# A change to a kernel

A Trainium2 kernel in raw Bass. Each change is traced through the code before it is run; then its result is given, and at the end why.

## The inputs

From the reference program:

~~~python
D_MODEL = 1024
BATCH = 1
SEQ = 512
DEPTH = 1
DEC_BATCH = 8
DEC_SEQ = 1
PAST_LEN = 512
PAGE_SIZE = 128
SSD_HEADS = 16
SSD_HEAD_DIM = 64
SSD_WIDTH = SSD_HEADS * SSD_HEAD_DIM
SSD_GROUPS = 2
SSD_STATE = 128
SSD_CONV = 4
SSD_CONV_DIM = SSD_WIDTH + 2 * SSD_GROUPS * SSD_STATE
SSD_CHUNK = 128
SC_WIDTH = 512
SC_CONV = 3
SB_HEADS = 8
SB_HEAD_DIM = 64
SB_WIDTH = SB_HEADS * SB_HEAD_DIM
SB_BLOCK = 128
SB_BIAS_INIT = -6.0
N_BRANCHES = 3
D_FF = 2816
EPS = 1e-6
IN_SPLITS = (N_BRANCHES * D_MODEL, SSD_WIDTH, SSD_CONV_DIM, SSD_HEADS,
             SC_WIDTH, SC_WIDTH, SC_WIDTH, SB_WIDTH, SB_WIDTH, SB_WIDTH)
IN_COLS = sum(IN_SPLITS)
kernel_name = "hybrid_ssd_shortconv_stickbreaking_macaron_step"
~~~

The reference program's inputs, by name, type and shape:

~~~text
x_prompt: float32 [1, 512, 1024]
x_sample: float32 [8, 1, 1024]
cache_sb_k: float32 [1, 40, 128, 8, 64]
cache_sb_v: float32 [1, 40, 128, 8, 64]
page_table: int32 [8, 4]
state_ssd: float32 [1, 8, 16, 64, 128]
state_ssd_conv: float32 [1, 8, 3, 1536]
state_sc_conv: float32 [1, 8, 2, 512]
ffn1_norm: float32 [1, 1024]
ffn1_w_gate: float32 [1, 1024, 2816]
ffn1_w_up: float32 [1, 1024, 2816]
ffn1_w_down: float32 [1, 2816, 1024]
mix_norm: float32 [1, 1024]
w_in: float32 [1, 1024, 8720]
gate_bias: float32 [1, 3072]
ssd_conv_w: float32 [1, 4, 1536]
ssd_conv_b: float32 [1, 1536]
ssd_dt_bias: float32 [1, 16]
ssd_a_log: float32 [1, 16]
ssd_d: float32 [1, 16]
ssd_norm: float32 [1, 1024]
sc_conv_w: float32 [1, 3, 512]
sb_q_norm: float32 [1, 64]
sb_k_norm: float32 [1, 64]
sb_logit_bias: float32 [1, 8]
w_proj_a: float32 [1, 1024, 1024]
w_proj_b: float32 [1, 512, 1024]
w_proj_c: float32 [1, 512, 1024]
w_out: float32 [1, 1024, 1024]
ffn2_norm: float32 [1, 1024]
ffn2_w_gate: float32 [1, 1024, 2816]
ffn2_w_up: float32 [1, 1024, 2816]
ffn2_w_down: float32 [1, 2816, 1024]
~~~

## The kernel

This version passes the check below. Parts that the changes do not touch are left out, as marked.

~~~python
from contextlib import ExitStack
import concourse.bass as bass
from concourse import mybir
F32 = mybir.dt.float32
F32R = mybir.dt.float32r
I32 = mybir.dt.int32
ALU = mybir.AluOpType
ACT = mybir.ActivationFunctionType
AX_X = mybir.AxisListType.X
ds = bass.ds
P = 128
D = 1024
NP = 512
NS = 8
T = NP + NS
HALF = T // 2
DT = D // P
D_FF = 2816
FT = D_FF // P
EPS = 1e-6
HD = 64
SB_HEADS = 8
SB_T = SB_HEADS * HD // P
PAGES = 4
SSD_HEADS = 16
SSD_T = SSD_HEADS * HD // P
GROUPS = 2
GT = SSD_T // GROUPS
CH = NP // P
XBC_T = SSD_T + 2 * GROUPS
SC_T = 4
# ... lines 32 to 51 left out
SLOTS = 4
# ... lines 53 to 55 left out
U_ATT, O_ATT = U_DT + 1, O_DT + 1
U_GATE, O_GATE = U_ATT + 8 * SB_T, O_ATT + 8 * SB_T
# ... lines 58 to 65 left out
SCORE_AT = [0, 512, 1024, 896]
SCORE_W = [512, 384, 256, 128]
# ... lines 68 to 72 left out
        self.sem, self.n = sem, n
    def now(self, i, k=0):
        return self.n * i + (self.n + k + 1)
    def before(self, i, k=0):
# ... lines 77 to 79 left out
        self.eng, self.sem, self.n, self.step = eng, sem, 0, 0
# ... lines 81 to 89 left out
def build(nc, ins, outs):
    ctx = ExitStack()
    with ctx:
        def sb(name, shape, dt=F32):
            return ctx.enter_context(nc.sbuf_tensor(name, shape, dt))
        def sem(name):
            return ctx.enter_context(nc.semaphore(name))
        ARENA = 128 * 1024
# ... lines 98 to 112 left out
        after = sb("after", [P, P])
# ... lines 114 to 125 left out
        ps = ctx.enter_context(nc.psum_tensor("ps", [P, 8, 512], F32))
        flat = ps[:, :, :].rearrange("p b c -> p (b c)")
        def plan(at, *tenants):
            made = []
            for name, shape, dt in tenants:
                size = 4
                for n in shape[1:]:
                    size *= n
                made.append(nc.alloc_sbuf_tensor_at(name, shape, dt, offset=arena_at + at))
                at += (size + 31) // 32 * 32
            assert at <= ARENA, (tenants[0][0], at, ARENA)
            return made + [at]
        x, after_x = plan(0, ("x", [P, DT, T], F32))
        hid_hi, hid_lo, _ = plan(after_x, ("hid_hi", [P, FT, T], F32R), ("hid_lo", [P, FT, T], F32R))
        m_hi, m_lo, y_hi, y_lo, _ = plan(ARENA - 4 * T * 48, ("m_hi", [P, DT, T], F32R), ("m_lo", [P, DT, T], F32R),
                                         ("y_hi", [P, 16, T], F32R), ("y_lo", [P, 16, T], F32R))
        part, _ = plan(ARENA - 4 * T * 40, ("part", [P, DT, T], F32))
        gates, end_gates = plan(after_x, ("gates", [P, GATE_SLOTS, T], F32))
        assert end_gates <= ARENA - 4 * T * 48
        zs, yc, yb, xb, qdec, dt_t, la_t, end_branch = plan(
# ... lines 146 to 148 left out
        ysq, ysum, _ = plan(4 * T * (SSD_T + SB_T + SC_T), ("ysq", [P, 2, T], F32), ("ysum", [P, GROUPS, T], F32))
        qr, kr, vr, qh, kh, v_tok, zb, lg, spl, strict, _ = plan(
            end_branch, ("qr", [P, T], F32), ("kr", [P, T], F32), ("vr", [P, T], F32), ("qh", [P, T], F32),
            ("kh", [P, T], F32), ("v_tok", [P, CH, P], F32), ("zb", [P, 2, SCORES], F32),
            ("lg", [P, 2, SCORES], F32), ("spl", [P, 2, SCORES], F32), ("strict", [P, P], F32))
        pages, q_row, qb, zd, lgd, spd, end_sample = plan(
# ... lines 155 to 161 stand in the diff
            ("dt_tok", [P, CH, SSD_HEADS], F32), ("la_tok", [P, CH, SSD_HEADS], F32),
            ("cs_tok", [P, CH, SSD_HEADS], F32), ("to_end", [P, CH, SSD_HEADS], F32),
            ("ch_dec", [P, CH, SSD_HEADS], F32), ("cs_t", [SSD_HEADS, T], F32),
            ("sprev", [P, XBC_T, 3, NS], F32), ("scprev", [P, SC_T, 2, NS], F32), ("cdec", [P, XBC_T, NS], F32),
            ("ctmp", [P, XBC_T, NS], F32), ("dtda", [P, SSD_T, 2, NS], F32), ("dtda_t", [SSD_HEADS, 2, NS], F32),
            ("xdd", [P, SSD_T, NS], F32), ("bc_row", [2 * GROUPS * NS, P], F32))
        (b_tok, cb, xd, xde, hin, gbuf, csc, state, stmp, outer, bb, cbb, ydec, scx, sctail, end_ssd) = plan(
            end_branch, ("b_tok", [P, GROUPS, CH, P], F32), ("cb", [P, GROUPS, NP], F32),
            ("xd", [P, 2, CH, P], F32), ("xde", [P, CH, P], F32),
            ("hin", [P, CH + 1, P], F32), ("gbuf", [P, 2, NP], F32), ("csc", [P, 2, NP], F32),
            ("state", [P, 2, NS, P], F32), ("stmp", [P, NS, P], F32), ("outer", [P, NS, P], F32), ("bb", [P, NS, P], F32),
            ("cbb", [P, NS, P], F32), ("ydec", [P, NS], F32), ("scx", [P, 2 + T], F32),
# ... lines 174 to 179 left out
        bc_kept = nc.dram_tensor("bc_kept", (2 * GROUPS * NS, P), F32, kind="Internal").ap()
        q_kept = nc.dram_tensor("q_kept", (SB_T * NS, P), F32, kind="Internal").ap()
        gates_kept = nc.dram_tensor("gates_kept", (P, GATES, T), F32, kind="Internal").ap()
        row_e, row_s, row_l = sq[0:SSD_HEADS, :], sumsq[0:SSD_HEADS, :], cs_t[:, :]
# ... lines 184 to 214 left out
        def signal(name, n):
            signals.append(Signal(sem(name), n))
            return signals[-1]
# ... lines 218 to 239 left out
        pages_used = signal("pages_used", SLOTS)
        kq_ready = signal("kq_ready", SLOTS)
        gate_kept = [sem("gate_kept0"), sem("gate_kept1")]
        spd_ready = sem("spd_ready")
        zd_ready = sem("zd_ready")
        lgd_ready = sem("lgd_ready")
# ... lines 246 to 251 stand in the diff
        b_turned = sem("b_turned")
        b_tok_ready = sem("b_tok_ready")
        cb_made = sem("cb_made")
        cb_ready = sem("cb_ready")
        yc_sampled = sem("yc_sampled")
        bc_turned = sem("bc_turned")
        bc_row_ready = sem("bc_row_ready")
        bc_row_kept = sem("bc_row_kept")
# ... lines 260 to 265 stand in the diff
        cdec_conved = sem("cdec_conved")
        xdd_ready = sem("xdd_ready")
        ssd_written = sem("ssd_written")
        conv_ready = signal("conv_ready", SLOTS)
        xs_ready = signal("xs_ready", SLOTS)
        xs_turned = signal("xs_turned", 2)
# ... lines 272 to 311 left out
        def round_unit(u0, step, kt):
            s, r = u0 % STAGES, u0 % SPLITS
            nc.scalar.wait_ge(w_landed[s], 16 * (u0 // STAGES + 1) + 16 // STAGES * step)
            nc.scalar.wait_ge(unit_done, u0 + 1 + step)
            nc.scalar.activation(w_hi[:, r, 0:kt, :], stage[:, s, 0:kt, :], ACT.Copy).then_inc(hi_ready, 1)
        def rest_unit(u0, step, kt):
            s, r = u0 % STAGES, u0 % SPLITS
            nc.vector.wait_ge(hi_ready, u0 + 1 + step)
            nc.vector.tensor_tensor(w_lo[:, r, 0:kt, :], stage[:, s, 0:kt, :], w_hi[:, r, 0:kt, :].bitcast(F32),
                                    ALU.subtract).then_inc(unit_split, 1)
        def multiply_unit(u0, step, o0, ostep, kt, rhs, start=True, stop=True, ready=None):
# ... lines 323 to 327 left out
            for k in range(kt):
# ... lines 329 to 331 left out
                for n, (wt, v) in enumerate(((w_hi, hi), (w_hi, lo), (w_lo, hi))):
                    for h in range(2):
                        mm = nc.tensor.matmul(out[:, h, :], wt[:, r, k, :], v[:, h * HALF:(h + 1) * HALF],
                                              start=start and k == 0 and n == 0,
                                              stop=stop and k == kt - 1 and n == 2)
            mm.then_inc(unit_done, 1)
        def evac_buffer(g):
            return (silu, prod)[g % 2]
        def take_gate(u0, o0, g, step=0):
            nc.vector.wait_ge(gate_kept[g % 2], 16 * (g // 2 + 1) + 8 * step)
            wait_unit(nc.vector, u0, step)
            nc.vector.tensor_tensor(halves(evac_buffer(g)[:, :]), acc(o0), halves(rstd[:, :]), ALU.mult
                                    ).then_inc(acc_read, 1)
        def keep_gate(o0, g, step=0):
            wait_output(nc.scalar, o0, step)
            nc.scalar.dma_start(gates_kept[:, ds(step + g, 1), :], evac_buffer(g)[:, :].unsqueeze(1)
                                ).then_inc(gate_kept[g % 2], 16)
# ... lines 349 to 370 left out
        def _(sp):
# ... lines 372 to 393 left out
            with sp.Fori(0, SB_T) as t:
                for j in range(8):
                    load_unit(U_ATT + j, 8 * t, w["w_in"][:, :, ds(t * w_in_step[j] + w_in_att[j], P)], DT)
                    if j == 5:
                        sp.wait_ge(qk_normed.sem, qk_normed.now(t, 1))
                        sp.dma_start(outs["k_t"][:, ds(t, 1), :], kh[:, :].unsqueeze(1)).then_inc(kv_written, 16)
                        sp.dma_start(outs["v_t"][:, ds(t, 1), :], vr[:, :].unsqueeze(1)).then_inc(kv_written, 16)
# ... lines 401 to 417 left out
            sp.wait_ge(yc_ready.sem, yc_ready.now(SB_T - 1))
            sp.dma_start(sprev[:, :, :, :], ins["ssd_prev"]).then_inc(conv_in, 16)
            sp.dma_start(scprev[:, :, :, :], ins["sc_prev"]).then_inc(conv_in, 16)
            sp.wait_ge(kv_written, 32 * SB_T + 32)
# ... lines 422 to 431 left out
            with sp.Fori(0, NS // SLOTS) as i:
                for b in range(SLOTS):
                    sp.wait_ge(pages_used.sem, pages_used.now(NS // SLOTS - 1, b))
                    sp.wait_ge(pvd_done.sem, pvd_done.before(i, b))
# ... lines 436 to 439 left out
            sp.wait_ge(pvd_done.sem, pvd_done.now(NS // SLOTS - 1, SLOTS - 1))
            def state_ap(dram, t):
                return dram[0, :, 2 * t:2 * t + 2].rearrange("b e p n -> (e p) b n")
            def load_state(t):
                k = t % 2
                if t >= 2:
                    sp.wait_ge(state_written[k], 16 * (t // 2))
                    sp.wait_ge(sample_done.sem, sample_done.now(0, t - 2))
                sp.dma_start(state[:, k, :, :], state_ap(ins["state_ssd"], t)).then_inc(state_landed[k], 16)
            def load_bc(g, k):
                rows = bc_kept[(GROUPS * k + g) * NS:(GROUPS * k + g + 1) * NS, :]
                sp.dma_start((bb, cbb)[k][:, :, :].rearrange("p b n -> p (b n)"),
                             rows.rearrange("b n -> (b n)").partition_broadcast(P)).then_inc(bc_landed[k], 16)
            def load_next(n):
                if n < 3 * SC_T:
                    load_sc(n)
# ... lines 456 to 464 stand in the diff
            sp.dma_start(outs["ssd_conv_s"][:, :, 0:2, :], sprev[:, :, 1:3, :]).then_inc(out_written, 16)
            sp.dma_start(outs["sc_conv_s"][:, :, 0, :], scprev[:, :, 1, :]).then_inc(out_written, 16)
            for t in range(SSD_T):
# ... lines 468 to 499 left out
        def _(act):
# ... lines 501 to 509 left out
            def inverse_rms(n):
# ... lines 511 to 515 left out
                nc.scalar.activation(rstd[:, :], rstd[:, :], ACT.Exp, scale=-0.5).then_inc(rstd_ready, 1)
            def ffn_a(n, u_a, o_a):
                def turn(a, i):
                    for j in range(4):
                        m = j // 2
                        h = 2 * i + (2 * a + m)
                        u, o = u_a + 4 * a + j, o_a + 4 * a + j
                        round_unit(u + 1, 4 * i, DT)
                        if a == 0 and j == 0:
                            inverse_rms(2 * (n - 1))
                            act.preload_act_table(ACT.Silu)
                        wait_output(act, o, 4 * i)
                        if j % 2 == 0:
                            nc.scalar.activation(silu[:, :], silu[:, :], ACT.Silu).then_inc(silu_ready, 1)
                        else:
                            nc.scalar.activation(hid_hi[:, ds(h, 1), :], prod[:, :].unsqueeze(1), ACT.Copy
                                                 ).then_inc(hid_hi_ready, 1)
# ... lines 533 to 555 left out
            with act.Fori(0, SB_T) as t:
                link.loop(t, 2 + 2 * 2 * 2)
                up = 8 * t
                def rms_inverse(k, dst):
# ... lines 560 to 562 left out
                    nc.scalar.activation(dst, dst, ACT.Exp, scale=-0.5).then_inc(qk_root.sem, 1)
# ... lines 564 to 570 left out
                def weights(e):
                    act.wait_ge(tail_taken.sem, tail_taken.now(t, e))
                    nc.scalar.activation(zb[:, e, :], zb[:, e, :], ACT.Exp).then_inc(w_exped.sem, 1)
# ... lines 574 to 588 left out
                round_unit(U_ATT + 7, up, DT)
                softplus_log(1)
                round_unit(U_ATT + 8, up, DT)
                weights(1)
            link.end(SB_T)
# ... lines 594 to 618 stand in the diff
            with act.Fori(0, NS // SLOTS) as i:
                for b in range(SLOTS):
                    pass_gate(G_PRE + b, SLOTS * i)
            act.wait_ge(zd_ready, 1)
            link(nc.scalar.activation(lgd[:, :, :, :], zd[:, :, :, :], ACT.Abs))
            link(nc.scalar.activation(lgd[:, :, :, :], lgd[:, :, :, :], ACT.Exp, scale=-1.0))
# ... lines 625 to 627 left out
            nc.scalar.activation(to_end[:, :, :], to_end[:, :, :], ACT.Exp).then_inc(prep_a, 1)
            nc.scalar.activation(ch_dec[:, :, :], flat[:, 7 * 512:7 * 512 + CH * SSD_HEADS].rearrange(
                "p (c h) -> p c h", c=CH), ACT.Exp).then_inc(prep_a, 1)
            keep_gate(O_GATE + G0_PREP, G0_PREP)
            act.wait_ge(wd_raw, 1)
            nc.scalar.activation(zd[:, :, :, :], zd[:, :, :, :], ACT.Exp).then_inc(wd_ready, 1)
# ... lines 634 to 640 left out
            def decays(t, e):
                act.wait_ge(seg_ready.sem, seg_ready.now(0, 2 * t + e))
                nc.scalar.activation(csc[:, e, :], ps[:, (6, 4)[e], :], ACT.Exp).then_inc(ecs_ready.sem, 1)
                nc.scalar.activation(gbuf[:, e, :], gbuf[:, e, :], ACT.Exp).then_inc(decay_ready.sem, 1)
# ... lines 645 to 647 left out
            with act.Fori(0, NS // SLOTS) as i:
                for b in range(SLOTS):
                    pass_gate(G0_V + b, SLOTS * i)
                    act.wait_ge(conv_ready.sem, conv_ready.now(i, b))
                    nc.scalar.activation(xb[:, ds(SLOTS * i + b, 1), 0:NP], (sq, sumsq)[b % 2][:, 0:NP].unsqueeze(1),
                                         ACT.Silu).then_inc(xs_ready.sem, 1)
# ... lines 654 to 690 left out
            for c in range(DT):
# ... lines 692 to 694 left out
                if c == 0:
                    act.preload_act_table_set("natural_log_exp_and_others")
                    for g in range(GROUPS):
# ... lines 698 to 700 left out
                        nc.scalar.activation(ysum[:, g, :], ysum[:, g, :], ACT.Exp, scale=-0.5).then_inc(yroot_ready, 1)
# ... lines 702 to 715 left out
        def _(dve):
# ... lines 717 to 735 left out
                def turn(a, i):
                    for j in range(4):
                        m = j // 2
                        h = 2 * i + (2 * a + m)
                        u, o = u_a + 4 * a + j, o_a + 4 * a + j
                        rest_unit(u + 1, 4 * i, DT)
                        if a == 0 and j == 0:
                            dve.wait_ge(rstd_ready, 2 * n - 1)
                        if j % 2 == 0:
                            wait_unit(dve, u, 4 * i)
                            scaled(halves(silu[:, :]), o).then_inc(acc_read, 1)
                        else:
                            dve.wait_ge(silu_ready, h + (1 + (n - 1) * FT))
                            link(nc.vector.tensor_tensor(silu[:, :], silu[:, :], rstd[:, :], ALU.mult))
                            wait_unit(dve, u, 4 * i)
                            nc.vector.tensor_tensor(halves(prod[:, :]), acc(o), halves(silu[:, :]), ALU.mult
                                                    ).then_inc(acc_read, 1)
                            dve.wait_ge(hid_hi_ready, h + (1 + (n - 1) * FT))
                            nc.vector.tensor_tensor(hid_lo[:, ds(h, 1), :], prod[:, :].unsqueeze(1),
                                                    hid_hi[:, ds(h, 1), :].bitcast(F32), ALU.subtract
                                                    ).then_inc(hid_ready, 1)
# ... lines 757 to 791 left out
            with dve.Fori(0, SB_T) as t:
# ... lines 793 to 802 left out
                def bias_z(e):
                    dve.wait_ge(scored.sem, scored.now(t, e))
                    for part in SCORE_PARTS:
                        nc.vector.tensor_scalar(zb[:, e, part], flat[:, 2048 + part.start:2048 + part.stop],
                                                sb_bias[:, ds(2 * t + e, 1)], None, ALU.add).then_inc(z_biased.sem, 1)
# ... lines 808 to 813 left out
                def softplus(e):
                    for n, part in enumerate(SCORE_PARTS):
                        dve.wait_ge(log_ready.sem, log_ready.now(t, 2 * e + n))
                        last = nc.vector.scalar_tensor_tensor(spl[:, e, part], zb[:, e, part], 0.0, lg[:, e, part],
# ... lines 818 to 868 left out
                nc.vector.tensor_copy(yc[:, ds(t, 1), 0:NP], ps[:, 7:8, :]).then_inc(yc_ready.sem, 1)
            link.end(SB_T)
            dve.wait_ge(q_turned, 1)
            nc.vector.tensor_copy(q_row[:, :], ps[0:SB_T * NS, 4, 0:P]).then_inc(q_row_ready, 1)
            dve.wait_ge(qk_normed.sem, qk_normed.now(SB_T - 1, 1))
            def pass_gate(g, step=0, first=(U_GATE, O_GATE)):
                rest_unit(first[0] + g + 1, step, DT)
                take_gate(first[0] + g, first[1] + g, g, step)
            def conv(dst, t):
                link(nc.vector.tensor_scalar(dst, xb[:, t, 0:NP], conv_w[:, 0, t:t + 1], conv_w[:, 4, t:t + 1],
                                             ALU.mult, ALU.add))
                for k in range(1, 4):
                    last = nc.vector.scalar_tensor_tensor(dst, xb[:, t, k:k + NP], conv_w[:, k, t:t + 1], dst,
                                                          ALU.mult, ALU.add)
                    if k < 3:
                        link(last)
# ... lines 885 to 907 stand in the diff
            def tap(k):
                return conv_w[:, k, :].unsqueeze(2).broadcast_to([P, XBC_T, NS])
            link(nc.vector.tensor_tensor(cdec[:, :, :], sprev[:, :, 0, :], tap(0), ALU.mult))
            for src, k in ((sprev[:, :, 1, :], 1), (sprev[:, :, 2, :], 2), (xb[:, :, 3 + NP:3 + T], 3)):
# ... lines 912 to 918 stand in the diff
                    dve.wait_ge(kq_ready.sem, kq_ready.now(i, b))
                    nc.vector.tensor_reduce(zd[:, :, ds(SLOTS * i + b, 1), :].rearrange("p g o h -> p (g o) h"),
                                            pages[:, b, :, :].rearrange("p g (h d) -> p g h d", d=HD), AX_X, ALU.add
                                            ).then_inc(pages_used.sem, 1)
            dve.wait_ge(pages_used.sem, pages_used.now(NS // SLOTS - 1, SLOTS - 1))
            nc.vector.tensor_tensor(zd[:, :, :, :].rearrange("p g b h -> p (g b) h"),
# ... lines 925 to 939 left out
            nc.vector.tensor_tensor(to_end[:, :, :], ps[:, 7, 0:CH * R].rearrange(tok, c=CH), cs_tok[:, :, :],
                                    ALU.subtract).then_inc(prep_d, 1)
            take_gate(U_GATE + G0_PREP, O_GATE + G0_PREP, G0_PREP)
            dve.wait_ge(taild_ready, 1)
            nc.vector.tensor_tensor(zd[:, :, :, :], zd[:, :, :, :],
                                    ps[:, 6, 0:PAGES * NS * SB_HEADS].rearrange("p (g b h) -> p g b h", g=PAGES, b=NS),
                                    ALU.subtract).then_inc(wd_raw, 1)
            pass_gate(G0_PREP + 1)
            dve.wait_ge(prep_p, 3)
            nc.vector.tensor_copy(cs_t[:, 0:NP], ps[0:R, 4, :]).then_inc(prep_d, 1)
            nc.vector.tensor_copy(dtda[:, :, :, :], ps[:, 5, 0:SSD_T * 2 * NS].rearrange(
                "p (t k b) -> p t k b", t=SSD_T, k=2)).then_inc(prep_d, 1)
            dve.wait_ge(prep_a, 9)
            dve.wait_ge(prep_d, 7)
            nc.vector.tensor_tensor(xdd[:, :, :], cdec[:, 0:SSD_T, :], dtda[:, :, 0, :], ALU.mult).then_inc(xdd_ready, 1)
            dve.wait_ge(bc_turned, 1)
# ... lines 956 to 961 stand in the diff
                    conved = (sq, sumsq)[b % 2][:, 0:NP].unsqueeze(1)
                    if b < 2:
                        dve.wait_ge(xs_ready.sem, xs_ready.before(i, b + 2))
                    else:
                        dve.wait_ge(xs_ready.sem, xs_ready.now(i, b - 2))
                    link(nc.vector.tensor_scalar(conved, xb[:, t, 0:NP], conv_w[:, 0, t], conv_w[:, 4, t], ALU.mult,
                                                 ALU.add))
                    for k in range(1, 4):
                        tap_ = nc.vector.scalar_tensor_tensor(conved, xb[:, t, k:k + NP], conv_w[:, k, t], conved,
                                                              ALU.mult, ALU.add)
# ... lines 972 to 993 stand in the diff
            gates_stored(dve, GATES - G_POST)
            dve.wait_ge(zs_ready, 1)
            def tile_xd(t):
                dve.wait_ge(xs_turned.sem, xs_turned.now(0, t))
                nc.vector.tensor_tensor(xd[:, t % 2, :, :].rearrange("p c (h d) -> p c h d", h=2),
                                        ps[:, 4, :].rearrange("p (c h d) -> p c h d", c=CH, h=2),
                                        dt_tok[:, :, 2 * t:2 * t + 2].unsqueeze(3).broadcast_to([P, CH, 2, HD]),
                                        ALU.mult).then_inc(xd_ready.sem, 1)
            def tile_states(t):
# ... lines 1003 to 1005 left out
                last = nc.vector.tensor_copy(hin[:, 1, :], ps[:, 5, 0:P])
                for c in range(1, CH):
                    link(last)
                    for e in range(2):
                        cols = slice(HD * e, HD * e + HD)
                        last = nc.vector.scalar_tensor_tensor(
                            hin[:, c + 1, cols], hin[:, c, cols], ch_dec[:, c, 2 * t + e:2 * t + e + 1],
                            ps[:, 5, P * c + HD * e:P * c + HD * e + HD], ALU.mult, ALU.add)
                last.then_inc(hin_ready.sem, 1)
            def head_seg(t, e):
                h = 2 * t + e
                dve.wait_ge(cs_spread.sem, cs_spread.now(0, h))
                for c in range(CH):
                    last = nc.vector.tensor_scalar(gbuf[:, e, P * c:P * c + P], ps[:, (6, 4)[e], P * c:P * c + P],
                                                   cs_tok[:, c, h:h + 1], 0.0, ALU.subtract, ALU.min)
                last.then_inc(seg_ready.sem, 1)
# ... lines 1022 to 1025 left out
            def tile_y(t):
# ... lines 1027 to 1029 left out
                nc.vector.tensor_tensor(zs[:, t, 0:NP], zs[:, t, 0:NP], x_t, ALU.mult).then_inc(y_ready.sem, 1)
# ... lines 1031 to 1040 left out
            def sc_unit(it, j):
# ... lines 1042 to 1047 left out
                elif j == 1:
# ... lines 1049 to 1051 left out
                    nc.vector.tensor_copy(sctail[:, it, :], scx[:, NP:2 + T]).then_inc(sc_tail_copied, 1)
# ... lines 1053 to 1058 left out
                    for n in range(2):
                        link(nc.vector.scalar_tensor_tensor(prod[:, NP:T], scprev[:, it, n, :],
                                                            sc_w[:, n, it:it + 1], prod[:, NP:T], ALU.mult, ALU.add))
                    link(nc.vector.tensor_tensor(prod[:, :], prod[:, :], rstd[:, :], ALU.mult))
                else:
                    nc.vector.tensor_tensor(halves(yb[:, it, :]), acc(o), halves(prod[:, :]), ALU.mult
                                            ).then_inc(acc_read, 1)
# ... lines 1066 to 1073 stand in the diff
                if t and t % 2 == 0:
                    sc_unit(it - 1, 2)
                tile_states(t)
# ... lines 1077 to 1087 left out
            def low_y(first, src, n, tiles):
                dve.wait_ge(yhi_ready, n + 1)
                nc.vector.tensor_tensor(y_lo[:, first:first + tiles, :], src,
                                        y_hi[:, first:first + tiles, :].bitcast(F32), ALU.subtract).then_inc(y_split, 1)
# ... lines 1092 to 1099 left out
            for c in range(DT):
# ... lines 1101 to 1108 left out
                if c in (1, 3):
                    g = c // 2
                    dve.wait_ge(yroot_ready, g + 1)
                    for t in range(GT * g, GT * g + GT):
                        last = nc.vector.scalar_tensor_tensor(zs[:, t, :], zs[:, t, :], ssd_cols[:, 1, t:t + 1],
                                                              ysum[:, g, :], ALU.mult, ALU.mult)
                    last.then_inc(yprod_ready, 1)
# ... lines 1116 to 1141 left out
        def _(pool):
# ... lines 1143 to 1145 left out
            nc.gpsimd.affine_select(out=ident[:, :], in_=ident[:, :], compare_op=ALU.not_equal, fill=1.0, base=0,
                                    pattern=[[-1, P]], channel_multiplier=1).then_inc(consts_set, 1)
            nc.gpsimd.affine_select(out=upto[:, :], in_=ones[:, :], compare_op=ALU.is_ge, fill=0.0, base=0,
                                    pattern=[[1, P]], channel_multiplier=-1).then_inc(consts_set, 1)
            nc.gpsimd.affine_select(out=after[:, :], in_=ones[:, :], compare_op=ALU.is_ge, fill=0.0, base=-1,
                                    pattern=[[-1, P]], channel_multiplier=1).then_inc(consts_set, 1)
            def add_squares(n):
                for k in range(DT):
# ... lines 1154 to 1156 left out
                    else:
                        pool.wait_ge(sumsq_ready, n * DT + k)
                        nc.gpsimd.tensor_tensor(sumsq[:, :], sumsq[:, :], sq[:, :], ALU.add).then_inc(sumsq_ready, 1)
# ... lines 1160 to 1165 left out
            with pool.Fori(0, NS // SLOTS) as i:
                for b in range(SLOTS):
# ... lines 1168 to 1170 left out
                    nc.gpsimd.tensor_tensor(tiles, tiles, query.unsqueeze(1).broadcast_to([P, PAGES, SB_T, P]),
                                            ALU.mult).then_inc(kq_ready.sem, 1)
            pool.wait_ge(kq_ready.sem, kq_ready.now(NS // SLOTS - 1, SLOTS - 1))
            e2 = expand[:, :, :].rearrange("h t m -> h (t m)")
            link(nc.gpsimd.memset(e2, 1.0))
            link(nc.gpsimd.affine_select(out=e2, in_=e2, compare_op=ALU.is_ge, fill=0.0, base=0,
# ... lines 1177 to 1182 stand in the diff
                total = ysum[:, t // GT, :]
                pool.wait_ge(ysq_ready, t + 1)
                if t % GT == 0:
                    nc.gpsimd.tensor_copy(total, ysq[:, t % 2, :]).then_inc(ysum_ready, 1)
                else:
                    pool.wait_ge(ysum_ready, t)
                    nc.gpsimd.tensor_tensor(total, total, ysq[:, t % 2, :], ALU.add).then_inc(ysum_ready, 1)
            pool.wait_ge(pvd_done.sem, pvd_done.now(NS // SLOTS - 1, SLOTS - 1))
            pool.wait_ge(prep_a, 11)
# ... lines 1192 to 1234 left out
        def _(pe):
            def stats(n):
                pe.wait_ge(sumsq_ready, DT * (n + 1))
                for h in range(2):
                    mm = nc.tensor.matmul(ps[:, 4 + h, 0:HALF], ones[:, :], sumsq[:, h * HALF:(h + 1) * HALF],
                                          start=True, stop=True)
                mm.then_inc(stats_ready, 1)
# ... lines 1242 to 1260 left out
            with pe.Fori(0, SB_T) as t:
                def unit(j):
                    multiply_unit(U_ATT + j, 8 * t, O_ATT + j, 8 * t, DT, xg)
                def head_sums(k, src):
# ... lines 1265 to 1269 left out
                    for h in range(2):
                        mm = nc.tensor.matmul(ps[:, 4 + 2 * k + h, 0:HALF], blocks[:, :],
                                              src[:, h * HALF:(h + 1) * HALF], start=True, stop=True)
                    mm.then_inc(qk_summed.sem, 1)
                def scores(e):
# ... lines 1275 to 1281 left out
                    mm.then_inc(scored.sem, 1)
                def tails(e):
                    pe.wait_ge(sp_ready.sem, sp_ready.now(t, e))
                    for j in range(CH):
                        at = SCORE_AT[j]
                        mm = nc.tensor.matmul(flat[:, 2048 + at:2048 + at + SCORE_W[j]], after[:, :],
                                              spl[:, e, at:at + SCORE_W[j]], start=True, stop=j == CH - 1)
                        for later in range(j + 1, CH):
                            skip = P * (later - j)
                            mm = nc.tensor.matmul(flat[:, 2048 + at + skip:2048 + at + SCORE_W[j]], ones[:, :],
                                                  spl[:, e, SCORE_AT[later]:SCORE_AT[later] + SCORE_W[later]],
                                                  start=False, stop=later == CH - 1)
                    mm.then_inc(tail_summed.sem, 1)
                def values(e):
                    pe.wait_ge(w_ready.sem, w_ready.now(t, e))
                    pe.wait_ge(v_tok_ready.sem, v_tok_ready.now(t))
                    cols = slice(HD * e, HD * e + HD)
                    for j in range(CH):
                        mm = nc.tensor.matmul(ps[cols, 7, P * j:NP], v_tok[:, j, cols],
                                              zb[:, e, SCORE_AT[j]:SCORE_AT[j] + SCORE_W[j]],
                                              start=j == 0, stop=j == CH - 1)
                    mm.then_inc(pv_done.sem, 1)
# ... lines 1304 to 1313 left out
                for c in range(CH):
                    mm = nc.tensor.transpose(ps[:, 7, P * c:P * c + P], vr[:, P * c:P * c + P], ident[:, :])
                mm.then_inc(v_turned.sem, 1)
# ... lines 1317 to 1333 left out
            R = SSD_HEADS
            pe.wait_ge(prep_d, 3)
            for c in range(CH):
                for bank, src in ((4, dt_t), (5, la_t)):
                    mm = nc.tensor.transpose(ps[:, bank, R * c:R * c + R], src[:, P * c:P * c + P], ident[0:R, 0:R])
            mm.then_inc(prep_p, 1)
# ... lines 1340 to 1346 left out
            for g in range(PAGES):
                for later in range(g, PAGES):
                    mm = nc.tensor.matmul(ps[:, 6, W8 * g:W8 * g + W8], (after if later == g else ones)[:, :],
                                          spd[:, later, :, :].rearrange("p b h -> p (b h)"), start=later == g,
                                          stop=later == PAGES - 1)
            mm.then_inc(taild_ready, 1)
# ... lines 1353 to 1357 left out
            pe.wait_ge(prep_a, 4)
            for t in range(SSD_T):
                mm = nc.tensor.matmul(ps[:, 5, 2 * NS * t:2 * NS * t + 2 * NS], expand[:, t, :],
                                      dtda_t[:, :, :].rearrange("p k b -> p (k b)"), start=True, stop=True)
            mm.then_inc(prep_p, 1)
            pe.wait_ge(prep_d, 7)
            pe.wait_ge(prep_a, 9)
            nc.tensor.transpose(ps[0:2 * GROUPS * NS, 4, 0:P], cdec[:, SSD_T:XBC_T, :].rearrange("p t b -> p (t b)"),
                                ident[:, :]).then_inc(bc_turned, 1)
            pe.wait_ge(wd_ready, 1)
            pe.wait_ge(prep_a, 11)
            with pe.Fori(0, NS // SLOTS) as i:
# ... lines 1370 to 1391 stand in the diff
            def spread(t, e):
                pe.wait_ge(head_cs_ready.sem, head_cs_ready.now(0, 2 * t + e))
                nc.tensor.matmul(ps[:, (6, 4)[e], :], ones[0:R, :], head_cs[e], start=True, stop=True
                                 ).then_inc(cs_spread.sem, 1)
            pe.wait_ge(xs_ready.sem, xs_ready.now(NS // SLOTS - 1, SLOTS - 1))
            def turn(t):
                if t:
                    pe.wait_ge(g_ready.sem, g_ready.now(0, 2 * t - 1))
                    pe.wait_ge(csc_ready.sem, csc_ready.now(0, 2 * t - 1))
# ... lines 1401 to 1408 stand in the diff
                spread(t, 1)
                pe.wait_ge(xde_ready.sem, xde_ready.now(0, t))
                pe.wait_ge(hin_ready.sem, hin_ready.now(0, t - 1))
                for c in range(CH):
                    mm = nc.tensor.matmul(ps[:, 5, P * c:P * c + P], b_tok[:, t // GT, c, :], xde[:, c, :], start=True,
                                          stop=True)
                mm.then_inc(states_ready.sem, 1)
                for j in ((0,), (1, 2))[t % 2]:
                    multiply_unit(u + j, 0, o + j, 0, DT, xg)
                for e in range(2):
# ... lines 1419 to 1423 left out
                    rows = slice(HD * e, HD * e + HD)
                    for c in range(CH):
                        cols = slice(P * c, P * c + P)
                        nc.tensor.matmul(ps[rows, 7, cols], xd[:, t % 2, c, rows], gbuf[:, e, cols], start=True, stop=False)
# ... lines 1428 to 1435 stand in the diff
            pe.wait_ge(ysum_ready, SSD_T)
            for g in range(GROUPS):
                for h in range(2):
                    mm = nc.tensor.matmul(ps[:, 4 + 2 * g + h, 0:HALF], ones[:, :],
                                          ysum[:, g, h * HALF:(h + 1) * HALF], start=True, stop=True)
                mm.then_inc(ysum_spread, 1)
            with pe.Fori(0, DT // 2) as i:
                for c in range(2):
# ... lines 1444 to 1446 left out
                    for n in range(2):
                        pe.wait_ge(y_split, n + 1)
                        pe.wait_ge(acc_read, o + n + 1 + 4 * i)
                        for k in range(4):
                            for m, (wt, v) in enumerate(((w_hi, y_hi), (w_hi, y_lo), (w_lo, y_hi))):
                                for h in range(2):
                                    mm = nc.tensor.matmul(acc(o + n)[:, h, :], wt[:, r, 4 * n + k, :],
                                                          v[:, 8 + 4 * n + k, h * HALF:(h + 1) * HALF],
                                                          start=k == 0 and m == 0, stop=k == 3 and m == 2)
                        mm.then_inc((b_done, unit_done)[n], 1)
# ... lines 1457 to 1465 left out
def kernel(**inputs):
# ... lines 1467 to 1470 left out
    def cols(v):
# ... lines 1472 to 1514 left out
~~~

## The check

Each version is built for the chip and then run in the instruction-level simulator with its race detector on. The run must end, and the outputs must be finite and agree with the reference within bounds. A version can fail by a data race, a semaphore race, a deadlock, NaN or inf, wrong values, a read of memory that it has not written, or a refusal by the build. The simulator fills memory that was never written with NaN and refuses most reads of bytes that still belong to an earlier tile. The race detector takes semaphore waits and drains, with what follows from them, as order. Queue order serves between TensorE's matmuls and transposes, except in the row-tile case below; on another engine it does not order a compute instruction's write after an earlier compute instruction's read, whatever the distance. It also counts as data races, when nothing orders them, two engines on one PSUM bank and 32-partition quadrant, reads included; two matmuls from different row tiles of one tiling mode into one bank and quadrant; and two Pool instructions in which different Q7 cores both read or both write the same 16 partitions, the cores being counted from each operand's start partition. A wait on an engine's compute instruction covers its earlier compute instructions. Most reads of SBUF or PSUM bytes last written under another tensor's name are refused, padding included.

## Change 1, to the kernel above

~~~diff
--- before.py
+++ after.py
@@ -155,7 +155,11 @@
             end_branch, ("pages", [P, SLOTS, PAGES, 512], F32), ("q_row", [SB_T * NS, P], F32),
             ("qb", [P, SB_T, NS, P], F32), ("zd", [P, PAGES, NS, SB_HEADS], F32),
             ("lgd", [P, PAGES, NS, SB_HEADS], F32), ("spd", [P, PAGES, NS, SB_HEADS], F32))
-        expand, _ = plan(end_sample - 4 * 3 * 256 - 4 * NS * 512, ("expand", [SSD_HEADS, SSD_T, P], F32))
+        expand, own, own_v, token_rows, wd4, at_ = plan(
+            end_sample - 4 * 3 * 256 - 4 * NS * 512, ("expand", [SSD_HEADS, SSD_T, P], F32),
+            ("own", [P, SB_HEADS, HD], F32), ("own_v", [P, NS // SLOTS, SB_HEADS * HD], F32),
+            ("token_rows", [P, SLOTS], F32), ("wd4", [P, PAGES, SLOTS * SB_HEADS], F32))
+        assert at_ <= end_sample - 4 * 3 * 256
         (bt, ct, dt_tok, la_tok, cs_tok, to_end, ch_dec, cs_t, sprev, scprev, cdec, ctmp, dtda, dtda_t, xdd, bc_row,
          _) = plan(
             end_sample, ("bt", [P, GROUPS, NP], F32), ("ct", [P, GROUPS, NP], F32),
@@ -246,6 +250,10 @@
         taild_ready = sem("taild_ready")
         wd_raw = sem("wd_raw")
         wd_ready = sem("wd_ready")
+        wd4_ready = signal("wd4_ready", 1)
+        own_set = sem("own_set")
+        own_v_ready = sem("own_v_ready")
+        v_summed = sem("v_summed")
         pvd_done = signal("pvd_done", SLOTS)
         expand_set = sem("expand_set")
         bc_conved = sem("bc_conved")
@@ -260,6 +268,8 @@
         bc_landed = [sem("b_landed"), sem("c_landed")]
         prep_d = sem("prep_d")
         prep_a = sem("prep_a")
+        s_used = sem("s_used")
+        inverse_ready = sem("inverse_ready")
         prep_p = sem("prep_p")
         conv_in = sem("conv_in")
         zs_ready = sem("zs_ready")
@@ -456,9 +466,10 @@
                 elif n < 3 * SC_T + G_POST:
                     load_gate(GATES - G_POST + n - 3 * SC_T, first=U_POST - (GATES - G_POST))
             sp.wait_ge(bc_row_kept, 16)
+            load_state(0)
+            sp.wait_ge(v_summed, 1)
             load_bc(0, 0)
             load_bc(0, 1)
-            load_state(0)
             sp.dma_start(outs["ssd_conv_p"], xb[:, :, NP:NP + 3]).then_inc(out_written, 16)
             sp.dma_start(outs["ssd_conv_s"][:, :, 2, :], xb[:, :, 3 + NP:3 + T]).then_inc(out_written, 16)
             sp.wait_ge(conv_in, 32)
@@ -594,25 +605,36 @@
             def pass_gate(g, step=0, first=(U_GATE, O_GATE)):
                 round_unit(first[0] + g + 1, step, DT)
                 keep_gate(first[1] + g, g, step)
+            def round_gate(g):
+                round_unit(U_GATE + g, 0, DT)
+            round_gate(1)
             act.wait_ge(prep_d, 1)
             link(nc.scalar.activation(row_e, dt_t[:, :], ACT.Abs))
             nc.scalar.activation(row_e, row_e, ACT.Exp, scale=-1.0).then_inc(prep_a, 1)
             nc.scalar.activation(ssd_rows[:, 1:2], ssd_rows[:, 1:2], ACT.Exp).then_inc(prep_a, 1)
-            pass_gate(0)
             act.wait_ge(prep_d, 2)
             nc.scalar.activation(row_l, row_s, ACT.Ln).then_inc(prep_a, 1)
+            act.wait_ge(prep_a, 3)
+            act.wait_ge(s_used, 1)
+            nc.scalar.activation(row_s, row_l, ACT.Exp, scale=-1.0).then_inc(inverse_ready, 1)
+            round_gate(2)
+            keep_gate(O_GATE, 0)
             act.wait_ge(prep_d, 3)
             nc.scalar.activation(dtda_t[:, 1, :], la_t[:, NP:T], ACT.Exp).then_inc(prep_a, 1)
-            pass_gate(1)
+            round_gate(3)
+            keep_gate(O_GATE + 1, 1)
+            act.preload_act_table(ACT.Silu)
             for g in range(2):
                 for k in range(GROUPS):
                     part = (bt, ct)[g][:, k, :]
                     act.wait_ge(bc_conved, GROUPS * g + k + 1)
                     nc.scalar.activation(part, part, ACT.Silu).then_inc(prep_a, 1)
-                if g == 1:
-                    act.wait_ge(cdec_conved, 1)
-                    nc.scalar.activation(cdec[:, :, :], cdec[:, :, :], ACT.Silu).then_inc(prep_a, 1)
-                pass_gate(2 + g)
+                if g == 0:
+                    round_gate(4)
+                    keep_gate(O_GATE + 2, 2)
+            act.wait_ge(cdec_conved, 1)
+            nc.scalar.activation(cdec[:, :, :], cdec[:, :, :], ACT.Silu).then_inc(prep_a, 1)
+            keep_gate(O_GATE + 3, 3)
             nc.scalar.activation(zs[:, :, :], zs[:, :, :], ACT.Silu).then_inc(zs_ready, 1)
             assert G_PRE == 4 and G_PREP == 2
             act.preload_act_table_set("natural_log_exp_and_others")
@@ -885,23 +907,27 @@
                 return last
             R = SSD_HEADS
             nc.vector.tensor_scalar(dt_t[:, :], dt_t[:, :], ssd_rows[:, 0:1], None, ALU.add).then_inc(prep_d, 1)
-            pass_gate(0)
+            rest_unit(U_GATE + 1, 0, DT)
             dve.wait_ge(prep_a, 1)
             nc.vector.tensor_scalar(row_s, row_e, 1.0, None, ALU.add).then_inc(prep_d, 1)
             dve.wait_ge(prep_d, 2)
-            link(nc.vector.scalar_tensor_tensor(la_t[:, :], row_s, -1.0, row_e, ALU.add, ALU.subtract))
-            dve.wait_ge(prep_a, 3)
-            link(nc.vector.reciprocal(row_s, row_s))
+            nc.vector.scalar_tensor_tensor(la_t[:, :], row_s, -1.0, row_e, ALU.add, ALU.subtract).then_inc(s_used, 1)
+            take_gate(U_GATE, O_GATE, 0)
+            rest_unit(U_GATE + 2, 0, DT)
+            dve.wait_ge(inverse_ready, 1)
+            dve.wait_ge(s_used, 1)
             link(nc.vector.tensor_tensor(la_t[:, :], la_t[:, :], row_s, ALU.mult))
             link(nc.vector.tensor_tensor(row_l, row_l, la_t[:, :], ALU.subtract))
             link(nc.vector.scalar_tensor_tensor(dt_t[:, :], dt_t[:, :], 0.0, row_l, ALU.max, ALU.add))
             nc.vector.tensor_copy(dtda_t[:, 0, :], dt_t[:, NP:T])
             nc.vector.tensor_scalar(la_t[:, :], dt_t[:, :], ssd_rows[:, 1:2], -1.0, ALU.mult, ALU.mult
                                     ).then_inc(prep_d, 1)
-            pass_gate(1)
+            take_gate(U_GATE + 1, O_GATE + 1, 1)
+            rest_unit(U_GATE + 3, 0, DT)
             for k in range(GROUPS):
                 conv(bt[:, k, :], SSD_T + k).then_inc(bc_conved, 1)
-            pass_gate(2)
+            take_gate(U_GATE + 2, O_GATE + 2, 2)
+            rest_unit(U_GATE + 4, 0, DT)
             for k in range(GROUPS):
                 conv(ct[:, k, :], SSD_T + GROUPS + k).then_inc(bc_conved, 1)
             dve.wait_ge(conv_in, 32)
@@ -912,7 +938,7 @@
                 link(nc.vector.tensor_tensor(ctmp[:, :, :], src, tap(k), ALU.mult))
                 link(nc.vector.tensor_tensor(cdec[:, :, :], cdec[:, :, :], ctmp[:, :, :], ALU.add))
             nc.vector.tensor_tensor(cdec[:, :, :], cdec[:, :, :], tap(4), ALU.add).then_inc(cdec_conved, 1)
-            pass_gate(3)
+            take_gate(U_GATE + 3, O_GATE + 3, 3)
             with dve.Fori(0, NS // SLOTS) as i:
                 for b in range(SLOTS):
                     pass_gate(G_PRE + b, SLOTS * i)
@@ -956,6 +982,9 @@
             nc.vector.tensor_copy(bc_row[:, :], ps[0:2 * GROUPS * NS, 4, 0:P]).then_inc(bc_row_ready, 1)
             with dve.Fori(0, NS // SLOTS) as i:
                 link.loop(i, 3 * SLOTS)
+                dve.wait_ge(wd_ready, 1)
+                nc.vector.tensor_copy(wd4[:, :, :].rearrange("p g (b h) -> p g b h", b=SLOTS),
+                                      zd[:, :, ds(SLOTS * i, SLOTS), :]).then_inc(wd4_ready.sem, 1)
                 for b in range(SLOTS):
                     pass_gate(G0_V + b, SLOTS * i)
                     t = ds(SLOTS * i + b, 1)
@@ -972,22 +1001,28 @@
                         if k < 3:
                             link(tap_)
                     tap_.then_inc(conv_ready.sem, 1)
+                dve.wait_ge(own_set, 1)
+                dve.wait_ge(pvd_done.sem, pvd_done.now(i, SLOTS - 1))
+                nc.vector.tensor_tensor(own_v[:, ds(i, 1), :], ps[:, 7:8, :],
+                                        own[:, :, :].rearrange("p h d -> p (h d)").unsqueeze(1), ALU.mult
+                                        ).then_inc(own_v_ready, 1)
+                dve.wait_ge(own_v_ready, i + 1)
             link.end(NS // SLOTS)
             dve.wait_ge(pvd_done.sem, pvd_done.now(NS // SLOTS - 1, SLOTS - 1))
             nc.vector.memset(hin[:, 0, :], 0.0)
             nc.vector.memset(scx[:, 0:2], 0.0)
-            pvd = ps[:, 7, 0:NS * SB_HEADS].rearrange("p (b t e) -> p e t b", b=NS, t=SB_T)
-            for e in range(2):
-                rows = slice(HD * e, HD * e + HD)
-                nc.vector.tensor_copy(yc[rows, :, NP:T], pvd[rows, e]).then_inc(yc_sampled, 1)
             for g in range(GROUPS):
                 dve.wait_ge(b_turned, g + 1)
                 nc.vector.tensor_copy(b_tok[:, g, :, :], ps[:, 4 + g, :].rearrange("p (c n) -> p c n", c=CH)
                                       ).then_inc(b_tok_ready, 1)
+            dve.wait_ge(v_summed, 1)
+            nc.vector.tensor_copy(yc[:, :, NP:T].rearrange("p t (i b) -> p t i b", i=NS // SLOTS),
+                                  ps[:, 6, 0:SB_T * NS].rearrange("p (i t b) -> p t i b", i=NS // SLOTS, t=SB_T)
+                                  ).then_inc(yc_sampled, 1)
             for g in range(GROUPS):
                 dve.wait_ge(cb_made, g + 1)
                 chunks = "p (c l) -> p c l"
-                nc.vector.tensor_tensor(cb[:, g, :].rearrange(chunks, c=CH), ps[:, 6 + g, :].rearrange(chunks, c=CH),
+                nc.vector.tensor_tensor(cb[:, g, :].rearrange(chunks, c=CH), ps[:, 7 - g, :].rearrange(chunks, c=CH),
                                         upto[:, :].unsqueeze(1).broadcast_to([P, CH, P]), ALU.mult
                                         ).then_inc(cb_ready, 1)
             dve.wait_ge(cb_ready, GROUPS)
@@ -1066,8 +1101,8 @@
             for t in range(SSD_T):
                 it = t // 2
                 u = U_SSD + 3 * it
+                tile_xd(t)
                 head_seg(t, 0)
-                tile_xd(t)
                 head_seg(t, 1)
                 if t:
                     tile_y(t - 1)
@@ -1177,6 +1212,14 @@
                                          pattern=[[1, SSD_T * P]], channel_multiplier=-HD))
             nc.gpsimd.affine_select(out=e2, in_=e2, compare_op=ALU.is_ge, fill=0.0, base=HD - 1,
                                     pattern=[[-1, SSD_T * P]], channel_multiplier=HD).then_inc(expand_set, 1)
+            link(nc.gpsimd.memset(own[:, :, :], 0.0))
+            link(nc.gpsimd.memset(token_rows[:, :], 0.0))
+            for b in range(SLOTS):
+                rows = slice(32 * b, 32 * b + 32)
+                nc.gpsimd.affine_select(out=own[rows, :, :], in_=own[rows, :, :], compare_op=ALU.not_equal, fill=1.0,
+                                        base=-SB_HEADS * b, pattern=[[-1, SB_HEADS], [0, HD]], channel_multiplier=1)
+                last = nc.gpsimd.memset(token_rows[rows, b:b + 1], 1.0)
+            last.then_inc(own_set, 1)
             pool.wait_ge(bc_row_ready, 1)
             pool.dma_start(bc_kept, bc_row[:, :]).then_inc(bc_row_kept, 16)
             def add_y(t):
@@ -1370,22 +1413,28 @@
                 for b in range(SLOTS):
                     gate(G0_V + b, SLOTS * i)
                     pe.wait_ge(page_landed[b], 64 * i + 64 * (NS // SLOTS + 1))
-                    for t in range(SB_T):
-                        for g in range(PAGES):
-                            mm = nc.tensor.matmul(ps[:, 7, ds(i * (2 * SB_T * SLOTS) + 2 * (SB_T * b + t), 2)],
-                                                  pages[:, b, g, P * t:P * t + P],
-                                                  zd[:, g, ds(SLOTS * i + b, 1), 2 * t:2 * t + 2].rearrange(
-                                                      "p o h -> p (o h)"), start=g == 0, stop=g == PAGES - 1)
+                    pe.wait_ge(wd4_ready.sem, wd4_ready.now(i))
+                    rows = slice(4 * SB_HEADS * b, 4 * SB_HEADS * (b + 1))
+                    for g in range(PAGES):
+                        mm = nc.tensor.matmul(ps[rows, 7, :], wd4[:, g, :],
+                                              pages[:, b, g, :], start=g == 0, stop=g == PAGES - 1)
                     mm.then_inc(pvd_done.sem, 1)
             for g in range(GROUPS):
                 for c in range(CH):
                     mm = nc.tensor.transpose(ps[:, 4 + g, P * c:P * c + P], bt[:, g, P * c:P * c + P], ident[:, :])
                 mm.then_inc(b_turned, 1)
-            pe.wait_ge(yc_sampled, 2)
+            pe.wait_ge(own_v_ready, NS // SLOTS)
+            for i in range(NS // SLOTS):
+                for t in range(SB_T):
+                    mm = nc.tensor.matmul(ps[:, 6, SLOTS * (SB_T * i + t):SLOTS * (SB_T * i + t + 1)],
+                                          own_v[:, i, P * t:P * t + P], token_rows[:, :], start=True, stop=True)
+            mm.then_inc(v_summed, 1)
             for g in range(GROUPS):
+                if g:
+                    pe.wait_ge(yc_sampled, 1)
                 for c in range(CH):
                     cols = slice(P * c, P * c + P)
-                    mm = nc.tensor.matmul(ps[:, 6 + g, cols], bt[:, g, cols], ct[:, g, cols], start=True, stop=True)
+                    mm = nc.tensor.matmul(ps[:, 7 - g, cols], bt[:, g, cols], ct[:, g, cols], start=True, stop=True)
                 mm.then_inc(cb_made, 1)
             pe.wait_ge(b_tok_ready, GROUPS)
             pe.wait_ge(cb_ready, GROUPS)
@@ -1401,8 +1450,8 @@
                 for c in range(CH):
                     mm = nc.tensor.transpose(ps[:, 4, P * c:P * c + P], x_tile(t)[:, P * c:P * c + P], ident[:, :])
                 mm.then_inc(xs_turned.sem, 1)
+            turn(0)
             spread(0, 0)
-            turn(0)
             for t in range(SSD_T):
                 u, o = U_SSD + 3 * (t // 2), O_SSD + 3 * (t // 2)
                 pe.wait_ge(xd_ready.sem, xd_ready.now(0, t))
@@ -1428,8 +1477,8 @@
                         mm = nc.tensor.matmul(ps[rows, 7, cols], hin[:, c, rows], csc[:, e, cols], start=False,
                                               stop=True)
                     if e == 0 and t < SSD_T - 1:
+                        turn(t + 1)
                         spread(t + 1, 0)
-                        turn(t + 1)
                 mm.then_inc(y_summed.sem, 1)
             for g in range(GATES - G_POST, GATES):
                 gate(g, first=(U_POST - (GATES - G_POST), O_POST - (GATES - G_POST)))
~~~

### Trace

1. The hunks, in order.
- Arena: `own`, `own_v`, `token_rows` and `wd4` join `expand` over `qb`.
- Semaphores: `wd4_ready`, `own_set`, `own_v_ready`, `v_summed`, `s_used`, `inverse_ready`.
- SP: `load_state(0)` comes first, then a wait on `v_summed`, then both `load_bc`.
- ACT: gates 0 to 3 split into `round_gate`/`keep_gate`; `row_s` becomes `Exp(-row_l)`.
- DVE: the same gate split; `reciprocal` goes.
- DVE: `wd4` and `own_v` enter the V loop; `yc` is copied from bank 6; `cb` reads bank `7 - g`; `tile_xd` precedes `head_seg(t, 0)`.
- Pool: builds `own` and `token_rows`.
- PE: pvd goes to `ps[rows, 7, :]`, sums go to bank 6, `turn` and `spread` swap.

2. Space. `qb` is 4\*8\*128\*4 = 16384 bytes, and the plan starts at its first byte. The tenants are 4096 + 2048 + 4096 + 32 + 512 = 10784, so the assert holds.
Counted from `end_branch`, `qb` starts at 32768 + 512 = 33280. Hence `expand` 33280–37376, `own` –39424, `own_v` –43520, `token_rows` –43552, `wd4` –44064.
The later plan puts `stmp` at 33280, `outer` at 37376, `bb` at 41472, `cbb` at 45568. `bb` covers part of `own_v` and all of `token_rows` and `wd4`; `load_bc` waits for `v_summed`, after PE's last reads of all three. `state` half 0 is 25088–29184, inside page slot 3, and SP already waited for the last `pvd_done`. Closed.

3. First writes over `qb`. Pool waits for the last `kq_ready` before `expand`, hence before `own`. DVE reaches `wd4` after the `kq_ready` waits of the key loop. Each new tensor has a writer before its reader: `own_set`, `wd4_ready`, `own_v_ready`. `token_rows` reaches PE through `own_set` and `own_v_ready`.

4. Pool cores. Could the quarter operations conflict, since cores count from the start partition? Both full memsets are linked before them. The quarter writes for b use the same cores on disjoint partitions. Pool's next printed full-width work follows the wait on pvd_done's last value, and trip 1 of pvd needs `wd4_ready`, which DVE gives after trip 0's `own_set` wait. Ordered.

5. Mask values. For partition p within the quarter, fill 1 occurs at p - h - 8b = 0, with p counted from the operand's start, as ScalarE-style per-operand channels would have it; the Trainium skill does not say for this instruction. So row 32b + 8b + h keeps columns 64h to 64h+63. `wd4` column 8b' + h is output row 32b + 8b' + h, so the mask picks b' = b and matching heads. `own_v[:, i, P * t:P * t + P]` against `token_rows` gives feature p of tile t for token b, at bank 6 column 4(4i + t) + b. The DVE copy reads `(i t b)`. The layout agrees.

6. PSUM legality. Each pvd output is 32 rows by 512 fp32: one bank, quadrant b. The Trainium skill's page PSUM says a first matmul clears has_written over the bank and the quadrants written, so the four slots keep separate accumulations. Operands are 128 partitions, hence one row tile. `own_v` has one PSUM input, which VectorE may take.

7. V loop trips. `wd4_ready.now(0)` = 2, `now(1)` = 3; `pvd_done.now(0, 3)` = 8, `now(1, 3)` = 12.
Trip 0: DVE writes `wd4`; PE runs slots 0 to 3; DVE waits 8, multiplies, waits `own_v_ready` 1.
Trip 1: DVE rewrites `wd4` after PE finished reading it, and PE's wait for 3 puts its bank 7 writes after DVE's read. `link.loop(i, 3 * SLOTS)` still counts three links per slot. `scx` later lies on `zd` bytes, but the `wd4` copies that read `zd` are covered through `wd4_ready` and `pvd_done`.

8. Banks after the loop. Bank 7 `cb` for g=0 follows `own_v_ready` 2. Bank 6 for g=1 follows `yc_sampled` 1, DVE's sole increment now. DVE reads `7 - g` after `cb_made`. Bank 6's earlier reader, `wd_raw`, precedes `wd_ready`, which PE waited for. Whether a left-out line waits for `yc_sampled` 2 is not shown.

9. Softplus. ACT reads `row_s` in Ln, DVE reads it for `la_t`; the overwrite waits `prep_a` 3 and `s_used` 1. DVE waits `inverse_ready` and `s_used` before multiplying; `row_l` is rewritten after ACT's read of it. exp(-ln s) is 1/s; the Trainium skill's ScalarE page gives exp errors of about 165 ULP, applied here to a rounding correction. Harmless.

10. Gate order. ACT: round 1, inverse, round 2, keep 0, round 3, keep 1, round 4, keep 2, keep 3. DVE: rest 1, take 0, rest 2, take 1, rest 3, take 2, rest 4, take 3. Round 2 needs an earlier unit done, not take 1. Inverse needs `s_used`, given before take 0. Take 2 needs keep 0, and take 3 needs keep 1, both issued earlier. Keep 2 needs take 2, after the two bt convs, which need no ACT step beyond round 3. The first `pass_gate(G_PRE)` rests U_GATE + 5, and 4 is already done. No cycle.

11. SP's new wait: can it starve? `v_summed` needs `own_v_ready` 2, which follows DVE's `pass_gate(G0_V+3, 4)`. That rests the unit after the last V gate, so ACT must round it and SP must have loaded it. If SP issued that load only after `wait_ge(v_summed, 1)`, the engines would hang. The printed lines between the V loop and `for t` issue no unit load. The deciding lines, 436 to 439 and 468 to 499, are left out. `load_next` tolerates n past the end, which fits a lookahead, and `load_sc` is defined earlier than it, which fits a first load before this point. The printed lines show no hang, only the possibility.

12. Turn and spread. PE's `turn(t+1)` waits `g_ready` and `csc_ready` for head 2t+1, then turns into bank 4. DVE's `tile_xd(t+1)` now reads bank 4 first, then `head_seg(t+1, 0)` reads bank 6: the same order as PE's. At t=0, `turn(0)` then `spread(0, 0)`. `spread(t, 1)` into bank 4 follows `xd_ready`. At t=7 no turn is issued. The printed order has no cycle; producers of `g_ready` are partly left out.

13. Weighing. The riskiest printed access is PE's trip 1 write of bank 7 over DVE's read, closed by PE's wait for `wd4_ready` 3, since DVE's trip 1 `wd4` copy comes after that read. The residual risk is the hang of step 11, followed by an unseen `yc_sampled` wait. No printed line produces a fault, so the forecast is a pass.

Verdict before the run: it passes the check (chance of passing: 70 in 100).

### Result

The version passed the check.

## Why change 1 passed

A near version failed with a data race:

~~~text
RaceCondition: Single-core race (core 0)
WRITE(own_v_85) without proper synchronization with prior op WRITE(bb_114) that updates b_landed to 16, but this WRITE only waited on b_landed >= 0. The prior op is SDMA packets on HWDGE queue of SP (qSPDynamicHW) engines 0,1,2,3,4,5,6,7,8,9,10,11,12,13,14,15 (#211 on engine 0).
Prior Instruction I-1207 :  SP DMACopy wait:S[bc_row_kept]>=16 out=[dt.float32@bb_114_set:[[1024, 128], [1, 1024]]] in=[dt.float32@bc_kept_set:[[0, 128], [1, 1024]]] queue=qSPDynamicHW mode=Copy oob_is_err=True cce_op=AluOpType.bypass single_packet=False ant_dge_precooked=True  update:S[b_landed]+=16
[cut]
~~~

From that version to this one:

~~~diff
--- before.py
+++ after.py
@@ -467,7 +467,8 @@
                     load_gate(GATES - G_POST + n - 3 * SC_T, first=U_POST - (GATES - G_POST))
             sp.wait_ge(bc_row_kept, 16)
+            load_state(0)
+            sp.wait_ge(v_summed, 1)
             load_bc(0, 0)
             load_bc(0, 1)
-            load_state(0)
             sp.dma_start(outs["ssd_conv_p"], xb[:, :, NP:NP + 3]).then_inc(out_written, 16)
             sp.dma_start(outs["ssd_conv_s"][:, :, 2, :], xb[:, :, 3 + NP:3 + T]).then_inc(out_written, 16)
~~~

The easiest place to break was memory shared across two plans. Counted from `end_branch`, `own_v` occupies bytes 39424–43520. `bb` occupies 41472–45568, so it covers the whole second half of `own_v`, `own_v[:, 1, :]`, and also `token_rows` and `wd4`.

In the near version SP issued `load_bc(0, 0)` after only `sp.wait_ge(bc_row_kept, 16)` and the earlier wait on the last `pvd_done`. DVE's trip 1 multiply into `own_v` also starts from that last `pvd_done`, so nothing ordered the two. The message names `WRITE(own_v_85)` against the prior `WRITE(bb_114)`, I-1207, and shows that DMA waiting only on `bc_row_kept`. The later write is likely that trip 1 multiply; its instruction is cut off.

`sp.wait_ge(v_summed, 1)` closes this. PE raises `v_summed` after `pe.wait_ge(own_v_ready, NS // SLOTS)` and after its matmuls have read `own_v` and `token_rows`; the `wd4` reads are earlier PE work. `load_state(0)` may go ahead of the wait, because half 0 of `state` lies at 25088–29184, in page bytes already released by the last `pvd_done`.

The deciding rule, that waits and drains, with what follows from them, must order a DMA's write and a compute engine's access to shared bytes, comes from the check as stated and the message.

On a chip. No chip run of this version is shown, and a pass in the simulator leaves that open.

The trace in hindsight. The forecast was right. Step 2 decided it: it laid `bb` over part of `own_v` and named the `v_summed` wait, which is the line the near version lacked. Step 11's possible hang rested on the left-out load lines, as did step 8's question about another `yc_sampled` wait; the pass settles both for the simulator. Step 5 guessed that channels count from the operand's start, and the correct values bear that guess out there.

To carry over. When new tensors are placed over bytes that a later plan reuses, add up the offsets and check that each later writer, DMA loads included, waits for the last use of the new tensor, not only for its own source data.
